# A change to a kernel

A Trainium2 kernel in Tile. Each change is traced through the code before it is run; then its result is given, and at the end why.

## The inputs

From the reference program:

~~~python
D_MODEL = 1024
BATCH = 1
SEQ = 1024
DEPTH = 1
DEC_BATCH = 8
DEC_SEQ = 1
PAST_LEN = 8192
PAGE_SIZE = 128
GLA_HEADS = 4
GLA_DK = D_MODEL // 2 // GLA_HEADS
GLA_DV = D_MODEL // GLA_HEADS
GLA_KEY_WIDTH = GLA_HEADS * GLA_DK
GLA_VAL_WIDTH = GLA_HEADS * GLA_DV
GATE_RANK = 16
GATE_TAU = 16.0
CHUNK = 64
POOL_WINDOWS = (2, 4, 8, 16)
POOL_GROUPS = 4
POOL_WIDTH = D_MODEL
POOL_GROUP_DIM = POOL_WIDTH // POOL_GROUPS
POOL_HIST = max(POOL_WINDOWS) - 1
N_MEM = 256
XA_HEADS = 4
XA_HEAD_DIM = D_MODEL // XA_HEADS
XA_WIDTH = XA_HEADS * XA_HEAD_DIM
N_BRANCH = 3
BRANCH_WIDTH = D_MODEL
EPS = 1e-6
SPLITS = (GLA_KEY_WIDTH, GLA_KEY_WIDTH, GLA_VAL_WIDTH, GLA_VAL_WIDTH, GATE_RANK,
          POOL_WIDTH, POOL_WIDTH, XA_WIDTH, XA_WIDTH, N_BRANCH * D_MODEL)
N_IN = sum(SPLITS)
kernel_name = 'gla_pool_xattn_hybrid_step'
_drawn_inputs = setup_inputs
def setup_inputs(seed: int = 0) -> dict:
    key = jax.random.key(seed)
    ks = jax.random.split(key, 24)
    f32 = jnp.float32
    nrm = lambda kk, shape, scale: jax.random.normal(kk, shape, f32) * scale
    return {
        'x_prompt': nrm(ks[0], (BATCH, SEQ, D_MODEL), 1.0),
        'x_sample': nrm(ks[1], (DEC_BATCH, DEC_SEQ, D_MODEL), 1.0),
        'mem_prompt': nrm(ks[2], (BATCH, N_MEM, D_MODEL), 1.0),
        'cache_mem_k': nrm(ks[3], (DEPTH, DEC_BATCH, N_MEM, XA_HEADS, XA_HEAD_DIM), 1.0),
        'cache_mem_v': nrm(ks[4], (DEPTH, DEC_BATCH, N_MEM, XA_HEADS, XA_HEAD_DIM), 1.0),
        'state_gla': nrm(ks[5], (DEPTH, DEC_BATCH, GLA_HEADS, GLA_DK, GLA_DV), 1.0),
        'state_pool': nrm(ks[6], (DEPTH, DEC_BATCH, POOL_HIST, POOL_WIDTH), 1.0),
        'w_in': nrm(ks[7], (DEPTH, D_MODEL, N_IN), D_MODEL ** -0.5),
        'w_a2': nrm(ks[8], (DEPTH, GATE_RANK, GLA_KEY_WIDTH), GATE_RANK ** -0.5),
        'b_a': nrm(ks[9], (DEPTH, GLA_KEY_WIDTH), 0.1),
        'gla_gain': 1.0 + nrm(ks[10], (DEPTH, GLA_VAL_WIDTH), 0.1),
        'pool_w': nrm(ks[11], (DEPTH, POOL_GROUPS, POOL_GROUP_DIM, POOL_GROUP_DIM), POOL_GROUP_DIM ** -0.5),
        'pool_scale': 1.0 + nrm(ks[12], (DEPTH, POOL_WIDTH), 0.1),
        'w_mk': nrm(ks[13], (DEPTH, D_MODEL, XA_WIDTH), D_MODEL ** -0.5),
        'w_mv': nrm(ks[14], (DEPTH, D_MODEL, XA_WIDTH), D_MODEL ** -0.5),
        'w_branch': nrm(ks[15], (DEPTH, N_BRANCH, BRANCH_WIDTH, D_MODEL), BRANCH_WIDTH ** -0.5),
        'w_out': nrm(ks[16], (DEPTH, D_MODEL, D_MODEL), D_MODEL ** -0.5),
        'norm_gain': 1.0 + nrm(ks[17], (DEPTH, D_MODEL), 0.1),
        'final_gain': 1.0 + nrm(ks[18], (D_MODEL,), 0.1),
    }
def setup_inputs(seed=0):
    import zlib
    import numpy as np
    out = dict(_drawn_inputs(seed))
    spreads = {}
    factors = {}
    for name, (base, spread) in spreads.items():
        noise = np.random.default_rng([zlib.crc32(name.encode()), seed]).standard_normal(out[name].shape)
        drawn = base * np.exp(spread * noise) if base else spread * noise
        out[name] = __import__('jax').numpy.asarray(drawn.astype(out[name].dtype))
    for name, factor in factors.items():
        out[name] = (out[name] * factor).astype(out[name].dtype)
    return out
~~~

## The kernel

This version passes the check below. Parts that the changes do not touch are left out, as marked.

~~~python
import math
from contextlib import ExitStack
import concourse.bass as bass
import concourse.tile as tile
from concourse import mybir
from concourse.masks import make_identity
from concourse._compat import with_exitstack
F32 = mybir.dt.float32
F32R = mybir.dt.float32r
I32 = mybir.dt.int32
U8 = mybir.dt.uint8
BF16 = mybir.dt.bfloat16
# ... lines 13 to 15 left out
P = 128
D = 1024
T = 1024
NS = 8
TT = T + NS
NK = D // P
NH = 4
DK = 128
DV = 256
NM = 256
EPS = 1e-6
TAU = 16.0
CH = ((0, 384), (384, 384), (768, 264))
HT = TT // 2
QT = HT // 2
CT = 256
GATE = 16
NE = 30
NR = 14
N_STEPS = 252
WINDOWS = (2, 4, 8, 16)
HIST = 15
O_Q, O_K, O_V, O_G, O_A, O_U, O_PG, O_XQ, O_XG, O_M = (
    0, 512, 1024, 2048, 3072, 3088, 4112, 5136, 6160, 7184)
EW = 1032
EXP_LN_SET = 6
@with_exitstack
def trunk_kernel(ctx: ExitStack, tc: tile.TileContext,
                 x_p, x_s, mem, ck, cv, st_gla, st_pool, w_in, w_a2, b_a, gla_gain,
                 pool_w, pool_scale, w_mk, w_mv, w_branch, w_out, norm_gain, final_gain,
                 y_p, y_s, o_mk, o_mv, o_gla_p, o_pool_p, o_gla_s, o_pool_s):
    nc = tc.nc
    x_p, x_s, mem = x_p[0], x_s[:, 0, :], mem[0]
    ck, cv, st_gla, st_pool = ck[0], cv[0], st_gla[0], st_pool[0]
    w_in, w_a2, b_a, gla_gain = w_in[0], w_a2[0], b_a[0], gla_gain[0]
    pool_w, pool_scale, w_mk, w_mv = pool_w[0], pool_scale[0], w_mk[0], w_mv[0]
    w_branch, w_out, norm_gain = w_branch[0], w_out[0], norm_gain[0]
    y_p, y_s = y_p[0], y_s[:, 0, :]
    o_mk, o_mv = (o[0, 0].rearrange("m h d -> m (h d)") for o in (o_mk, o_mv))
    o_gla_p, o_pool_p, o_gla_s, o_pool_s = o_gla_p[0, 0], o_pool_p[0, 0], o_gla_s[0], o_pool_s[0]
    nosync = mybir.DependencyInfo(mybir.DependencyClass.NoSync, mybir.DependencyReason.DATA)
    table = {"load": None, "others": [], "exps": [], "new": []}
    def exp_ln_table():
        load = nc.scalar.add_instruction(mybir.InstLoadActFuncSet(
            act_func_set_id=EXP_LN_SET, name=nc.get_next_instruction_name(), engine=nc.scalar.engine,
# ... lines 61 to 64 left out
    def act(out, x, func, **kw):
        i = nc.scalar.activation(out, x, func, **kw)
        if func in (AF.Sigmoid, AF.Silu):
            table["others"].append(i)
            for e in table["exps"]:
                tc.add_manual_dep(i.ins, e.ins.name, nosync, reason="table set")
        else:
            tc.add_manual_dep(i.ins, table["load"].ins.name, nosync, reason="table set")
            table["new"].append(i)
        return i
    def other_table():
        table["exps"], table["new"] = table["new"], []
    exp_ln_table()
    cp = ctx.enter_context(tc.tile_pool(name="cp", bufs=1))
    dr = ctx.enter_context(tc.tile_pool(name="dr", bufs=1, space=bass.MemoryType.DRAM))
# ... lines 80 to 86 stand in the diff
        return ps.tile([P, 512], F32, tag="pz", name="pz", bufs=2)
    def shaped(t, shape):
        n = math.prod(shape)
        t = t[:, :n]
        if len(shape) == 2:
            t = t.rearrange("p (a b) -> p a b", a=shape[0])
        elif len(shape) == 3:
            t = t.rearrange("p (a b c) -> p a b c", a=shape[0], b=shape[1])
        return t
    def E(shape, dt=F32, name="e"):
        return shaped(ep.tile([P, EW], dt, tag="e", name=name), shape)
    def R(shape, dt=F32, name="r"):
        return shaped(wk.tile([P, 512], dt, tag="ring", name=name, bufs=NR), shape)
    def RAW(name):
        return wk.tile([P, 4, CT], F32, tag="raw", name=name, bufs=3)
    def W2(name, dt=F32R):
        return wk.tile([P, 4, P], dt, tag="w2", name=name, bufs=10)
    def Q(name):
        return wk.tile([P, QT], F32, tag="q", name=name, bufs=5)
    def tiny(w, name="t", bufs=8):
        return wk.tile([P, 16], F32, tag="t", name=name, bufs=bufs)[:, :w]
    ident = cp.tile([P, P], F32, name="ident")
    make_identity(nc, ident)
    nmask = cp.tile([P, P], U8, name="nmask")
    mkf = R([P], name="mkf")
# ... lines 112 to 115 left out
    zeros = cp.tile([P, P], F32, name="zeros")
    nc.gpsimd.memset(zeros, 0.0)
    smask = cp.tile([P, CT], BF16, name="smask")
    nc.gpsimd.memset(smask, 1.0)
    nc.gpsimd.memset(smask.rearrange("p (c t) -> p c t", t=64)[:, :, 0:1], 0.0)
    epst = cp.tile([P, 4], F32, name="epst")
    nc.gpsimd.memset(epst[:, 1:2], 1.0)
    nc.gpsimd.memset(epst[:, 2:3], -0.5 * math.log(DK))
# ... lines 124 to 133 stand in the diff
    nc.gpsimd.iota(rci, pattern=[[1, 16]], base=1, channel_multiplier=0)
    rcf = tiny(16, "rcf")
    nc.vector.tensor_copy(rcf, rci)
    for g, w in enumerate(WINDOWS):
        nc.vector.tensor_scalar(rc[:, g, :], rcf, float(w), None, op0=ALU.min)
    nc.vector.reciprocal(rc, rc)
    sel = cp.tile([P, 4, NS], F32, name="sel")
    nc.gpsimd.memset(sel, 1.0)
    for g, w in enumerate(WINDOWS):
        nc.gpsimd.affine_select(out=sel[:120, g, :], in_=sel[:120, g, :], compare_op=ALU.is_ge, fill=0.0,
                                base=-(HIST + 1 - w), pattern=[[-HIST, NS]], channel_multiplier=1)
# ... lines 145 to 154 stand in the diff
    brs = [cp.tile([P, NK, NS], F32, name=f"brs{n}") for n in range(3)]
    als = cp.tile([P, NS], F32, name="als")
    S_XG, S_PG, S_G, S_XQ, S_Q, S_K, S_V, S_U = 0, 8, 16, 24, 32, 36, 40, 48
    def smp_of(j, n=1):
        return smp[:, NS * j:NS * (j + n)].rearrange("p (a b) -> p a b", a=n)
    nc.gpsimd.dma_start(out=o_pool_s[:, 0:HIST - 1, :], in_=st_pool[:, 1:HIST, :])
    def scratch(n, name, shape):
        return [dr.tile(list(shape), F32, name=f"{name}{i}") for i in range(n)]
    PAIR = (P, 4, HT)
    xq_scr, v_scr = scratch(NH, "xqs", (NS, 256)), scratch(NH, "vs", (NS, 256))
    acc_scr = [scratch(NK, f"acc{n}_", (P, TT)) for n in range(2)]
    mkv_scr = [scratch(NH, f"mkvs{o}", (P, 2, DV)) for o in range(2)]
    al_scr = scratch(2, "als", (P, HT))
    q_scr, k_scr, v_scr4, g_scr = (scratch(n, s, PAIR) for n, s in ((2, "qsc"), (2, "ksc"), (4, "vsc"), (4, "gsc")))
    u_scr, pg_scr, xq_raw, xg_scr = (scratch(4, s, PAIR) for s in ("usc", "pgsc", "xqsc", "xgsc"))
    m_scr = [scratch(4, f"msc{n}_", PAIR) for n in range(3)]
    br_scr = [scratch(4, f"brsc{n}_", (P, 2, T)) for n in range(3)]
    def split(dst_hi, dst_lo, src, scale=None):
        if scale is None:
# ... lines 174 to 178 left out
    def split_r(src, shape, name, scale=None):
        hi, lo = R(shape, F32R, name + "h"), R(shape, F32R, name + "l")
        split(hi, lo, src, scale)
        return hi, lo
# ... lines 183 to 186 left out
    def rstd_of(ssq, inv_n, parts=P):
        n = ssq.shape[-1]
        v = tiny(n, "rv")[:parts]
        r = tiny(n, "rr")[:parts]
        q = tiny(n, "rq")[:parts]
        nc.vector.tensor_scalar(v, ssq, inv_n, EPS, op0=ALU.mult, op1=ALU.add)
        act(r, v, AF.Ln)
        act(r, r, AF.Exp, scale=-0.5)
        nc.vector.tensor_tensor(q, r, r, op=ALU.mult)
        nc.vector.tensor_tensor(q, q, v, op=ALU.mult)
        nc.vector.tensor_scalar(q, q, -0.5, 1.5, op0=ALU.mult, op1=ALU.add)
        nc.vector.tensor_tensor(r, r, q, op=ALU.mult)
        return r
    xs_t = E([D], name="xs")[:NS]
    nc.sync.dma_start(out=xs_t, in_=x_s)
    x_t, memx = [], []
    def load_x(tb):
        x_t.append(E([D], name=f"x{tb}"))
# ... lines 205 to 218 stand in the diff
        def load(self):
            self.raw = []
            for i in range(2):
                raw = RAW("raw")
                nc.sync.dma_start(out=raw, in_=self.src.rearrange("(k p) n -> p k n", p=P)[:, 4 * i:4 * i + 4])
                self.raw.append(raw)
        def operands(self):
            lo, hi = self.raw
            a11, a12, a21, a22 = lo[:, :, :P], hi[:, :, :P], lo[:, :, P:], hi[:, :, P:]
            def of(x, y, op):
                s = wk.tile([P, 4, P], F32, tag="ws", name="ws", bufs=3)
                nc.vector.tensor_tensor(s, x, y, op=op)
                return s
            def parts(src, name):
# ... lines 233 to 235 left out
            yield parts(a11, "a11")
            yield parts(a12, "a12")
# ... lines 238 to 247 left out
    for off, dst, s0 in ((O_XG, xg_scr, S_XG), (O_PG, pg_scr, S_PG), (O_G, g_scr, S_G)):
        pairs += [Pair(cols_of(off + 2 * P * j), AF.Silu, dst[j], s0 + 2 * j) for j in range(4)]
    for off, dst, s0, n in ((O_XQ, xq_raw, S_XQ, 4), (O_Q, q_scr, S_Q, 2), (O_K, k_scr, S_K, 2),
                            (O_V, v_scr4, S_V, 4), (O_U, u_scr, S_U, 4)):
# ... lines 252 to 256 left out
    for i in range(NPAIR):
        seq += [(i, j) for j in range(1, 5)]
        if i + 1 < NPAIR:
            seq.append((i + 1, 0))
# ... lines 261 to 264 left out
    def prepare(n):
        while prep["n"] < min(n + 1, len(seq)):
# ... lines 267 to 270 left out
            left[i, j] = next(p.gen)
            if j == 2 and i + 1 < NPAIR:
                pairs[i + 1].load()
            prep["n"] += 1
# ... lines 275 to 280 stand in the diff
            t = PZ()
            for j in range(2):
                for a in range(2):
                    k = 2 * k2 + j
# ... lines 285 to 318 stand in the diff
            if k % 2 == 0:
                h.append(E([2, HT], name=f"h{i}{k}"))
            t = PX()
            for j in range(4):
                nc.tensor.transpose(t[:, j * P:(j + 1) * P], xt[j][:, k * P:(k + 1) * P], ident)
            dst = h[k // 2][:, k % 2, :512]
            if k % 2:
                nc.scalar.activation(dst, t, AF.Copy, scale=ngain[:, k:k + 1])
            else:
                nc.vector.tensor_scalar(dst, t, ngain[:, k:k + 1], None, op0=ALU.mult)
    def sample_columns(ts, i, h):
        tv = ts.rearrange("p (k b) -> p k b", b=NS)
        for k2 in range(4):
            nc.vector.tensor_tensor(h[k2][:, :, 512:HT], tv[:, 2 * k2:2 * k2 + 2, 4 * i:4 * i + 4],
                                    ngain[:, 2 * k2:2 * k2 + 2, None].to_broadcast([P, 2, 4]), op=ALU.mult)
    def gate_half(i, h):
        al = R([512], name="al")
        for c in range(2):
            t = PZ()
# ... lines 338 to 360 left out
    def run_product(n):
# ... lines 362 to 417 left out
        else:
            for c in product(p.x, n, False):
                dst = piece(p.e2, 1, c)
                if p.func is not None:
                    act(dst, p.x[c][:, :QT], p.func)
                else:
                    nc.scalar.activation(dst, p.x[c][:, :QT], AF.Copy)
                if c:
                    s = None
                    if p.s0 is not None:
                        s = smp[:, NS * p.s0 + 4:NS * p.s0 + 12].rearrange("p (a b) -> p a b", b=4)
                    store(p.e2, slice(1, 3), s)
                yield
    def chunk_of(scr, c):
        return scr[:, c // 2:4:2, (c % 2) * CT:(c % 2 + 1) * CT]
    def br_chunk(n, h, c):
        return br_scr[n][h][:, :, c * CT:(c + 1) * CT]
    def loaded(src, shape, name):
        t = R(shape, name=name)
        nc.sync.dma_start(out=t, in_=src)
        return t
    def perm(ap):
        return ap.rearrange("p (j r) -> p r j", j=4)[:, 0:2, :]
# ... lines 441 to 458 stand in the diff
            for i in range(2):
                cs = slice(j * P, (j + 1) * P)
                mm3(t[:, j * NM:(j + 1) * NM], xh[:, i, cs], xl[:, i, cs], mh[:, i], ml[:, i], i == 0, i == 1)
        nm = tiny(2, "nm")
        nc.vector.tensor_reduce(nm, t.rearrange("p (j m) -> p j m", j=2), axis=AX.X, op=ALU.max, negate=True)
        p = R([2, NM], name="p")
        sm = tiny(2, "sm")
        for j in range(2):
            act(p[:, j], t[:, j * NM:(j + 1) * NM], AF.Exp, bias=nm[:, j:j + 1], accum_out=sm[:, j:j + 1])
        nc.vector.reciprocal(sm, sm)
        for j in range(2):
            nc.vector.tensor_scalar(p[:, j], p[:, j], sm[:, j:j + 1], None, op0=ALU.mult)
        cross["p", h, c] = p
    def cross_weights(h, c):
        p = cross["p", h, c]
        t = PZ()
        for a in range(2):
# ... lines 476 to 485 stand in the diff
            for a in range(2):
                mm3(t[:, i * CT:(i + 1) * CT], vh[:, a, cs], vl[:, a, cs], ph[:, a], pl_[:, a], a == 0, a == 1)
        nc.vector.tensor_tensor(g, t.rearrange("p (i t) -> p i t", i=2), g, op=ALU.mult)
        nc.gpsimd.dma_start(out=br_chunk(2, h, c), in_=g)
    def cross_sample(h):
        xs = tiny(16, "xs").rearrange("p (i b) -> p i b", i=2)
        nc.gpsimd.tensor_scalar(xs, smp_of(S_XQ + 2 * h, 2), 1.0 / 16.0, None, op0=ALU.mult)
        t = PZ()
        for i in range(2):
            nc.tensor.transpose(t[:NS, i * P:(i + 1) * P], xs[:, i], ident)
        qn = R([DV], name="qn")
        nc.scalar.activation(qn[:NS], t[:NS, :DV], AF.Copy)
        nc.gpsimd.dma_start(out=xq_scr[h], in_=qn[:NS])
        yield
        sc = wk.tile([P, 16], F32, tag="sc", name="sc", bufs=2)
        for b2 in range(4):
            qb = R([2, DV], name="qb")
            nc.gpsimd.dma_start(out=qb, in_=xq_scr[h][2 * b2:2 * b2 + 2].partition_broadcast(P))
            for bb in range(2):
                b = 2 * b2 + bb
                kc = loaded(ck[b, :, h, :].rearrange("(a p) d -> p a d", p=P), [2, DV], "kc")
                for a in range(2):
                    nc.vector.tensor_tensor_reduce(kc[:, a, :], kc[:, a, :], qb[:, bb, :],
                                                   scale=1.0, scalar=0.0, op0=ALU.mult, op1=ALU.add,
                                                   accum_out=sc[:, a * NS + b:a * NS + b + 1])
            yield
        yield
        t = PZ()
        for a in range(2):
            nc.tensor.transpose(t[:NS, a * P:(a + 1) * P], sc[:, a * NS:(a + 1) * NS], ident)
        nm = tiny(1, "nm")[:NS]
        nc.vector.tensor_reduce(nm, t[:NS, :NM], axis=AX.X, op=ALU.max, negate=True)
        p = R([NM], name="ps")[:NS]
        sm = tiny(1, "sm")[:NS]
        act(p, t[:NS, :NM], AF.Exp, bias=nm, accum_out=sm)
        nc.vector.reciprocal(sm, sm)
        nc.vector.tensor_scalar(p, p, sm, None, op0=ALU.mult)
        yield
        yield
        t = PZ()
        for a in range(2):
            nc.tensor.transpose(t[:, a * NS:(a + 1) * NS], p[:, a * P:(a + 1) * P], ident[:NS, :NS])
# ... lines 528 to 545 stand in the diff
            nc.tensor.transpose(t[:, i * P:(i + 1) * P], cs[:, i * P:(i + 1) * P], ident)
        for i in range(2):
# ... lines 548 to 559 stand in the diff
        def memory(n):
            if n % 4 == 0:
                cross_memory(n // 4)
        def weights(n):
            cross_weights(n // 4, n % 4)
# ... lines 565 to 578 stand in the diff
                        yield
        for _ in samples:
            yield
    def chain_of(gens):
        for g in gens:
            yield from g
    gla = {}
    def gate_exps(t, w, h, z, m):
        nc.scalar.activation(z, t, AF.Abs, bias=bav[:, h:h + 1])
        nc.vector.tensor_scalar(m, t, bav[:, h:h + 1], 0.0, op0=ALU.add, op1=ALU.min)
# ... lines 589 to 600 stand in the diff
        b, z = bz[:, 0], bz[:, 1]
        gate_exps(t[:, :CT], CT, h, z, b)
        nc.vector.tensor_tensor_scan(b, smask, b, 0.0, op0=ALU.mult, op1=ALU.add)
        bl = b.rearrange("p (c e t) -> p c e t", e=2, t=64)[:, :, :, 63]
        dec = wk.tile([P, 4], F32, tag="dec", name="dec", bufs=3)
        d2 = dec.rearrange("p (c e) -> p c e", e=2)
        act(d2, bl, AF.Exp, scale=1.0 / TAU)
        decp = wk.tile([P, 2], F32, tag="decp", name="decp", bufs=3)
        nc.vector.tensor_tensor(decp, d2[:, :, 0], d2[:, :, 1], op=ALU.mult)
        blp = wk.tile([P, 4], F32, tag="blp", name="blp", bufs=2)
        blp2 = blp.rearrange("p (c e) -> p c e", e=2)
        nc.gpsimd.tensor_copy(blp2[:, :, 1], bl[:, :, 1])
        nc.gpsimd.tensor_tensor(blp2[:, :, 0], bl[:, :, 0], bl[:, :, 1], op=ALU.add)
        k, q = kq[:, 0], kq[:, 1]
        kiqi = R([2, CT], name="kiqi")
        ki, qi = kiqi[:, 0], kiqi[:, 1]
        act(z, b, AF.Exp, scale=1.0 / TAU, bias=lnq_c)
        nc.vector.tensor_tensor(q, q, z, op=ALU.mult)
        q4, qi4 = (x.rearrange("p (a e t) -> p a e t", e=2, t=64) for x in (q, qi))
        nc.gpsimd.tensor_copy(qi4[:, :, 0], q4[:, :, 0])
        nc.gpsimd.tensor_tensor(qi4[:, :, 1], q4[:, :, 1], d2[:, :, 0:1].to_broadcast([P, 2, 64]), op=ALU.mult)
        act(z, b, AF.Exp, scale=-1.0 / TAU)
        nc.vector.tensor_tensor(ki, k, z, op=ALU.mult)
        nc.vector.tensor_tensor(z.rearrange("p (c t) -> p c t", t=64), blp[:, :, None].to_broadcast([P, 4, 64]),
                                b.rearrange("p (c t) -> p c t", t=64), op=ALU.subtract)
        act(z, z, AF.Exp, scale=1.0 / TAU)
        nc.vector.tensor_tensor(k, k, z, op=ALU.mult)
# ... lines 628 to 635 stand in the diff
        t = PZ()
        nc.tensor.matmul(t[0:64, 0:P], lhsT=ki[:, 0:64], rhs=qi, start=True, stop=True)
        nc.tensor.matmul(t[64:P, 0:P], lhsT=ki[:, 64:P], rhs=qd, start=True, stop=True)
        nc.tensor.transpose(t[:, P:2 * P], kt, ident)
        for i in range(2):
            nc.tensor.transpose(t[:, (2 + i) * P:(3 + i) * P], v[:, i, cs], ident)
        nc.vector.copy_predicated(t[:, 0:P], nmask, zeros)
        gla["w", h, pr] = split_r(t, [512], "akv")
    def gla_recur(h, pr):
        c, cs = pr // 2, slice((pr % 2) * P, (pr % 2 + 1) * P)
        hi, lo = gla["w", h, pr]
        _, kiqi, decp = gla["g", h, c]
        st = gla.get(("st", h))
        t = PZ()
# ... lines 650 to 652 left out
        if st is not None:
            nc.tensor.matmul(to, lhsT=kiqi[:, 1, cs], rhs=st, start=False, stop=True)
        s2 = wk.tile([P, DV], F32, tag="st", name="st", bufs=2)
        if st is None:
            nc.vector.tensor_copy(s2, td)
        else:
            nc.vector.scalar_tensor_tensor(s2, st, decp[:, pr % 2:pr % 2 + 1], td, op0=ALU.mult, op1=ALU.add)
        gla["st", h] = s2
        if pr == 7:
            nc.gpsimd.dma_start(out=o_gla_p[h], in_=s2)
        if pr % 2 == 0:
            sq = wk.tile([P, 2], F32, tag="sq", name="sq", bufs=3)
            gla["o", h, c] = R([2, DV], name="on"), sq
        on, sq = gla["o", h, c]
        nc.scalar.activation(on[:, pr % 2], to, AF.Copy)
        nc.scalar.activation(to, to, AF.Square, accum_out=sq[:, pr % 2:pr % 2 + 1])
        if pr % 2:
# ... lines 670 to 678 stand in the diff
                nc.tensor.transpose(t[:, i * CT + j * P:i * CT + (j + 1) * P], on[:, j, i * P:(i + 1) * P], ident)
        for i in range(2):
            nc.vector.scalar_tensor_tensor(g[:, i], t[:, i * CT:(i + 1) * CT], ggain[:, 2 * h + i:2 * h + i + 1], g[:, i],
                                           op0=ALU.mult, op1=ALU.mult)
        nc.gpsimd.dma_start(out=br_chunk(0, h, c), in_=g)
    def gla_sample(h):
        t = PZ()
        for i in range(2):
            nc.tensor.transpose(t[:NS, i * P:(i + 1) * P], smp_of(S_V + 2 * h + i)[:, 0], ident)
        vs = R([DV], name="vs")
        nc.scalar.activation(vs[:NS], t[:NS, :DV], AF.Copy)
        nc.gpsimd.dma_start(out=v_scr[h], in_=vs[:NS])
        yield
        t = PZ()
        nc.tensor.matmul(t[:, :NS], lhsT=w2[:, h * P:(h + 1) * P], rhs=als, start=True, stop=True)
        z, m = tiny(NS, "gz"), tiny(NS, "gm")
        gate_exps(t[:, :NS], NS, h, z, m)
        dec = wk.tile([P, NS], F32, tag="as", name="as", bufs=2)
        act(dec, m, AF.Exp, scale=1.0 / TAU)
        for i in range(2):
            nc.gpsimd.tensor_scalar(qm[:, 4 * i:4 * i + 4, i], smp_of(S_Q + h)[:, 0, 4 * i:4 * i + 4], DK ** -0.5, None,
# ... lines 700 to 726 stand in the diff
        yield
        t = PZ()
        for i in range(2):
            nc.tensor.transpose(t[:, i * P:(i + 1) * P], os_[:, i * P:(i + 1) * P], ident)
        for i in range(2):
            nc.vector.scalar_tensor_tensor(perm8(brs[0][:, 2 * h + i]), perm(t[:, i * P:(i + 1) * P]),
                                           ggain[:, 2 * h + i:2 * h + i + 1], perm8(smp_of(S_G + 2 * h + i)[:, 0]),
                                           op0=ALU.mult, op1=ALU.mult)
        yield
# ... lines 736 to 742 stand in the diff
            ph, pc = divmod(n - 1, 4)
            if n + 1 < N:
                gla_gates(*divmod(n + 1, 4))
                yield
            if n < N:
                gla_within(h, 2 * c)
# ... lines 749 to 765 stand in the diff
    def pool_steps():
        for g, w in enumerate(WINDOWS):
            raw = loaded(pool_w[g].rearrange("(k p) n -> p k n", p=P), [2, DV], "pwr")
            pw = split_r(raw, [2, DV], "pw")
            hist = R([DV], name="hist")
            nc.sync.dma_start(out=hist[:NS * HIST], in_=st_pool.rearrange("b j c -> (b j) c")[:, g * DV:(g + 1) * DV])
            us = smp_of(S_U + 2 * g, 2)
            t = PZ()
# ... lines 774 to 778 left out
            f = tiny(16, "f8").rearrange("p (i b) -> p i b", i=2)
            ds = wk.tile([P, 2, NS], F32, tag="ds", name="ds", bufs=2)
            nc.vector.tensor_tensor(f, t[:, :2 * NS].rearrange("p (i b) -> p i b", i=2), us, op=ALU.add)
            nc.vector.scalar_tensor_tensor(ds, f, 1.0 / w, us, op0=ALU.mult, op1=ALU.subtract)
            hr = R([DV], name="hr")
            nc.scalar.activation(hr[:NS], t[:NS, P:3 * P], AF.Copy)
            nc.gpsimd.dma_start(out=o_pool_s[:, HIST - 1, g * DV:(g + 1) * DV], in_=hr[:NS])
            yield
            diffs = {}
            def windows(c):
                n = HALO + CT
                c0 = (c % 2) * CT
                diff = R([2, CT], name="df")
                for i in range(2):
# ... lines 793 to 798 left out
                    if c % 2:
                        nc.sync.dma_start(out=u, in_=u_scr[g][:, row, c0 - HALO:c0 + CT])
                    else:
                        nc.sync.dma_start(out=u[:, HALO:], in_=u_scr[g][:, row, c0:c0 + CT])
                    if c == 3:
                        if i == 0:
                            diffs["tail"] = []
                        diffs["tail"].append(u)
                    s, step = u, 1
                    while step < w:
                        s2 = R([n], name="sw")
                        lo = 2 * step - 1
                        nc.vector.tensor_tensor(s2[:, lo:n], s[:, lo:n], s[:, lo - step:n - step], op=ALU.add)
                        s, step = s2, 2 * step
                    u0 = 0
                    if c == 0:
                        u0 = 16
                        f = tiny(16, "f")
                        nc.vector.tensor_tensor(f, s[:, HALO:HALO + 16], rc[:, g, :], op=ALU.mult)
# ... lines 818 to 827 stand in the diff
                    for k in range(2):
                        mm3(t[:, i * CT:(i + 1) * CT], pw[0][:, k, cs], pw[1][:, k, cs], dh[:, k], dl[:, k], k == 0, k == 1)
                for i in range(2):
                    nc.vector.scalar_tensor_tensor(gt[:, i], t[:, i * CT:(i + 1) * CT], pscale[:, 2 * g + i:2 * g + i + 1],
                                                   gt[:, i], op0=ALU.mult, op1=ALU.mult)
                nc.gpsimd.dma_start(out=br_chunk(1, g, c), in_=gt)
            windows(0)
            t = PZ()
            for i in range(2):
                for k in range(2):
                    nc.tensor.matmul(t[:, i * NS:(i + 1) * NS], lhsT=raw[:, k, i * P:(i + 1) * P], rhs=ds[:, k],
                                     start=k == 0, stop=k == 1)
            for i in range(2):
                nc.vector.scalar_tensor_tensor(brs[1][:, 2 * g + i], t[:, i * NS:(i + 1) * NS],
                                               pscale[:, 2 * g + i:2 * g + i + 1], smp_of(S_PG + 2 * g + i)[:, 0],
                                               op0=ALU.mult, op1=ALU.mult)
# ... lines 844 to 856 left out
    mem = mem_units()
# ... lines 858 to 864 left out
    def fill():
        s = state["slot"] = state["slot"] + 1
        if s % 2 == 0:
            next(mem, None)
        due = STEPS * (s - FIRST) // (LAST - FIRST)
        while state["done"] < due and next(steps, "end") != "end":
            state["done"] += 1
    def emit(n):
        prepare(n + AHEAD)
        if seq[n] == (12, 1):
# ... lines 875 to 883 stand in the diff
        nc.tensor.transpose(ts[:, k * NS:(k + 1) * NS], xs_t[:, k * P:(k + 1) * P], ident[:NS, :NS])
    tss = wk.tile([P, 64], F32, tag="tss", name="tss", bufs=1)
    nc.vector.tensor_copy(tss, ts[:, :64])
    sample_columns(tss, 0, hA)
    prepare(0)
# ... lines 889 to 901 stand in the diff
    for k in range(2):
        nc.vector.tensor_tensor(hA[k], hB[k], hA[k], op=ALU.subtract)
        t2.append(E([2, HT], name="t2"))
# ... lines 905 to 907 left out
    next(mem)
# ... lines 909 to 911 left out
    next(mem)
# ... lines 913 to 916 left out
    next(mem)
# ... lines 918 to 929 left out
    def branch_k(n, k):
        hi, lo = E([2, HT], F32R, name=f"bh{n}"), E([2, HT], F32R, name=f"bl{n}")
        for hf in range(2):
            raw = loaded(br_scr[n][k // 2][:, k % 2, 512 * hf:512 * hf + 512], [512], "brr")
# ... lines 934 to 938 left out
    def fetch(u):
        o, n, d = units[u]
        raw = RAW("wbr").rearrange("p a b -> p (a b)").rearrange("p (k n) -> p k n", k=NK)
# ... lines 942 to 965 left out
    def w_out_unit(k, hf):
        raw = loaded(w_out[k * P:(k + 1) * P, 512 * hf:512 * hf + 512], [512], "wor")
# ... lines 968 to 978 left out
    for u, (o, n, d) in enumerate(units):
# ... lines 980 to 984 left out
        ts = [PX() for _ in CH]
# ... lines 986 to 989 left out
        for t, (c0, cw) in zip(ts, CH):
            cs = slice(c0, c0 + cw)
# ... lines 992 to 1013 left out
    for tb in order:
# ... lines 1015 to 1020 left out
        sq = tiny(4, "sq")[:m]
        parts = [(0, 512, 512), (512, 1024, 256 if tb == order[-1] else 512)]
# ... lines 1023 to 1036 left out
        dst = y_p[tb * P:(tb + 1) * P] if tb < 8 else y_s
# ... lines 1038 to 1048 left out
def kernel(**inputs):
# ... lines 1050 to 1056 left out
    for name in _INS:
        a = _np.ascontiguousarray(inputs[name])
        arrays[f"in_{name}_dram"] = a
        args.append(nc.dram_tensor(f"in_{name}_dram", a.shape, _mybir.dt.from_np(a.dtype), kind="ExternalInput").ap())
    for i, (shape, dtype) in enumerate(_OUTS):
        dt = _mybir.dt.from_np(_np.dtype(dtype))
        args.append(nc.dram_tensor(f"out_{i}_dram", shape, dt, kind="ExternalOutput").ap())
# ... lines 1064 to 1067 left out
~~~

## The check

Each version is built for the chip and then run in the instruction-level simulator with its race detector on. The run must end, and the outputs must be finite and agree with the reference within bounds. A version can fail by a data race, a semaphore race, a deadlock, NaN or inf, wrong values, a read of memory that it has not written, or a refusal by the build. The simulator fills memory that was never written with NaN and refuses most reads of bytes that still belong to an earlier tile. Tile gives a tile its slot at its first write; tiles of one tag take their slots in the order in which the code first writes them, while other ready work may be reordered; a deadlock over slots is found when the kernel is built. The race detector takes semaphore waits and drains, with what follows from them, as order. Queue order serves between TensorE's matmuls and transposes, except in the row-tile case below; on another engine it does not order a compute instruction's write after an earlier compute instruction's read, whatever the distance. It also counts as data races, when nothing orders them, two engines on one PSUM bank and 32-partition quadrant, reads included; two matmuls from different row tiles of one tiling mode into one bank and quadrant; and two Pool instructions in which different Q7 cores both read or both write the same 16 partitions, the cores being counted from each operand's start partition. A wait on an engine's compute instruction covers its earlier compute instructions. Most reads of SBUF or PSUM bytes last written under another tensor's name are refused, padding included.

## Change 1, to the kernel above

~~~diff
--- before.py
+++ after.py
@@ -80,7 +80,7 @@
     ep = ctx.enter_context(tc.tile_pool(name="ep", bufs=NE))
     wk = ctx.enter_context(tc.tile_pool(name="wk", bufs=1))
     ps = ctx.enter_context(tc.tile_pool(name="ps", bufs=1, space=bass.MemoryType.PSUM))
-    ctx.enter_context(tc.manual_schedule(engines={nc.tensor.engine}))
+    ctx.enter_context(tc.manual_schedule(engines={nc.tensor.engine, nc.sync.engine}))
     def PX():
         return ps.tile([P, 512], F32, tag="px", name="px", bufs=6)
     def PZ():
@@ -124,10 +124,10 @@
     one_c, lnq_c = epst[:, 1:2], epst[:, 2:3]
     vec = cp.tile([P, 32], F32, name="vec")
     with nc.allow_non_contiguous_dma(reason="small per-channel vectors"):
-        nc.gpsimd.dma_start(out=vec[:, 0:8], in_=norm_gain.rearrange("(k p) -> p k", p=P))
-        nc.gpsimd.dma_start(out=vec[:, 8:16], in_=gla_gain.rearrange("(k p) -> p k", p=P))
-        nc.gpsimd.dma_start(out=vec[:, 16:24], in_=pool_scale.rearrange("(k p) -> p k", p=P))
-        nc.gpsimd.dma_start(out=vec[:, 24:28], in_=b_a.rearrange("(k p) -> p k", p=P))
+        nc.scalar.dma_start(out=vec[:, 0:8], in_=norm_gain.rearrange("(k p) -> p k", p=P))
+        nc.scalar.dma_start(out=vec[:, 8:16], in_=gla_gain.rearrange("(k p) -> p k", p=P))
+        nc.scalar.dma_start(out=vec[:, 16:24], in_=pool_scale.rearrange("(k p) -> p k", p=P))
+        nc.scalar.dma_start(out=vec[:, 24:28], in_=b_a.rearrange("(k p) -> p k", p=P))
     ngain, ggain, pscale, bav = vec[:, 0:8], vec[:, 8:16], vec[:, 16:24], vec[:, 24:28]
     rc = cp.tile([P, 4, 16], F32, name="rc")
     rci = tiny(16, "rci").bitcast(I32)
@@ -145,10 +145,10 @@
         nc.gpsimd.affine_select(out=sel[:120, g, :], in_=sel[:120, g, :], compare_op=ALU.is_ge, fill=0.0,
                                 base=HIST - 1, pattern=[[HIST, NS]], channel_multiplier=-1)
     pm = cp.tile([P, 2, NS, 32], F32, name="pm")
-    nc.gpsimd.memset(pm, 0.0)
+    nc.vector.memset(pm, 0.0)
     qm = pm[:, 0]
     w2 = cp.tile([P, 512], F32, name="w2")
-    nc.gpsimd.memset(w2, 0.0)
+    nc.vector.memset(w2, 0.0)
     ssq = cp.tile([P, 16], F32, name="ssq")
     nc.vector.memset(ssq, 1.0)
     smp = cp.tile([P, 57 * NS], F32, name="smp")
@@ -205,14 +205,12 @@
         nc.sync.dma_start(out=x_t[tb], in_=x_p[tb * P:(tb + 1) * P, :])
     for tb in range(4):
         load_x(tb)
-    for a in range(2):
-        memx.append(E([D], name=f"memx{a}"))
-        nc.sync.dma_start(out=memx[a], in_=mem[a * P:(a + 1) * P, :])
     wa = R([NK, 32], name="wa")
-    nc.gpsimd.memset(wa, 0.0)
-    nc.sync.dma_start(out=wa[:, :, :GATE], in_=w_in[:, O_A:O_A + GATE].rearrange("(k p) n -> p k n", p=P))
-    for j in range(4):
-        nc.sync.dma_start(out=w2[32 * j:32 * j + GATE], in_=w_a2)
+    nc.vector.memset(wa, 0.0)
+    def small_loads():
+        nc.sync.dma_start(out=wa[:, :, :GATE], in_=w_in[:, O_A:O_A + GATE].rearrange("(k p) n -> p k n", p=P))
+        for j in range(4):
+            nc.sync.dma_start(out=w2[32 * j:32 * j + GATE], in_=w_a2)
     class Pair:
         def __init__(self, src, func, dst, s0):
             self.src, self.func, self.dst, self.s0 = src, func, dst, s0
@@ -275,6 +273,10 @@
     pairs[0].load()
     for tb in range(4, 8):
         load_x(tb)
+    small_loads()
+    for a in range(2):
+        memx.append(E([D], name=f"memx{a}"))
+        nc.sync.dma_start(out=memx[a], in_=mem[a * P:(a + 1) * P, :])
     memT = []
     def mem_transposed():
         for k2 in range(NK // 2):
@@ -285,34 +287,42 @@
                     nc.tensor.transpose(t[:, j * NM + a * P: j * NM + (a + 1) * P], memx[a][:, k * P:(k + 1) * P], ident)
             memT.append(R([2, NM], name="memT"))
             nc.vector.tensor_copy(memT[k2].rearrange("p j m -> p (j m)"), t)
+    def mem_weights(n):
+        h, o = divmod(n, 2)
+        raw = [R([2, DV], name="wm") for _ in range(4)]
+        for i in range(4):
+            nc.sync.dma_start(out=raw[i], in_=(w_mk, w_mv)[o][i * 256:(i + 1) * 256, h * DV:(h + 1) * DV]
+                              .rearrange("(k p) n -> p k n", p=P))
+        return raw
     def mem_units():
-        for h in range(NH):
-            for o, (w, dst) in enumerate(((w_mk, o_mk), (w_mv, o_mv))):
-                raw = [R([2, DV], name="wm") for _ in range(4)]
-                for i in range(4):
-                    nc.sync.dma_start(out=raw[i], in_=w[i * 256:(i + 1) * 256, h * DV:(h + 1) * DV]
-                                      .rearrange("(k p) n -> p k n", p=P))
-                for a in range(2):
-                    t = PZ()
-                    for k in range(NK):
-                        nc.tensor.matmul(t[:, :DV], lhsT=memT[k // 2][:, k % 2, a * P:(a + 1) * P],
-                                         rhs=raw[k // 2][:, k % 2], start=k == 0, stop=k == NK - 1)
-                    m = Q("mkv")[:, :DV]
-                    nc.scalar.activation(m, t[:, :DV], AF.Copy)
-                    nc.gpsimd.dma_start(out=dst[a * P:(a + 1) * P, h * DV:(h + 1) * DV], in_=m)
-                    nc.gpsimd.dma_start(out=mkv_scr[o][h][:, a], in_=m)
-                    yield
+        ahead = mem_weights(0)
+        yield
+        for n in range(2 * NH):
+            h, o = divmod(n, 2)
+            raw, ahead = ahead, mem_weights(n + 1) if n + 1 < 2 * NH else None
+            for a in range(2):
+                t = PZ()
+                for k in range(NK):
+                    nc.tensor.matmul(t[:, :DV], lhsT=memT[k // 2][:, k % 2, a * P:(a + 1) * P],
+                                     rhs=raw[k // 2][:, k % 2], start=k == 0, stop=k == NK - 1)
+                m = Q("mkv")[:, :DV]
+                nc.scalar.activation(m, t[:, :DV], AF.Copy)
+                nc.gpsimd.dma_start(out=(o_mk, o_mv)[o][a * P:(a + 1) * P, h * DV:(h + 1) * DV], in_=m)
+                nc.gpsimd.dma_start(out=mkv_scr[o][h][:, a], in_=m)
+                yield
     hA, hB = [], []
-    def norm_rows(ts, cols, parts=P):
+    def norm_rows(ts, cols):
         for j, x in enumerate(ts):
+            m = x.shape[0]
             jk = E([D], name="junk")
-            nc.scalar.activation(jk[:parts], x, AF.Square, accum_out=ssq[:parts, cols + j:cols + j + 1])
-        r = rstd_of(ssq[:parts, cols:cols + len(ts)], 1.0 / D, parts)
+            nc.scalar.activation(jk[:m], x, AF.Square, accum_out=ssq[:m, cols + j:cols + j + 1])
+        r = rstd_of(ssq[:, cols:cols + len(ts)], 1.0 / D)
         for j, x in enumerate(ts):
+            m = x.shape[0]
             if j % 2:
-                nc.scalar.activation(x, x, AF.Copy, scale=r[:, j:j + 1])
+                nc.scalar.activation(x, x, AF.Copy, scale=r[:m, j:j + 1])
             else:
-                nc.vector.tensor_scalar(x, x, r[:, j:j + 1], None, op0=ALU.mult)
+                nc.vector.tensor_scalar(x, x, r[:m, j:j + 1], None, op0=ALU.mult)
     def half_transposed(i, h):
         xt = x_t[4 * i:4 * i + 4]
         for k in range(NK):
@@ -441,18 +451,21 @@
     def perm8(ap):
         return ap.rearrange("p (i j) -> p i j", i=2)
     cross = {}
+    def cross_load(h):
+        cross["raw", h] = [loaded(mkv_scr[o][h], [2, DV], "mkv") for o in range(2)]
     def cross_memory(h):
-        mk = loaded(mkv_scr[0][h], [2, DV], "mk")
-        mv = loaded(mkv_scr[1][h], [2, DV], "mv")
+        mk, mv = cross["raw", h]
         t = PZ()
         for i in range(2):
             for a in range(2):
                 nc.tensor.transpose(t[:, i * NM + a * P:i * NM + (a + 1) * P], mk[:, a, i * P:(i + 1) * P], ident)
         cross["mk", h] = split_r(t.rearrange("p (i m) -> p i m", i=2), [2, NM], "mkT")
         cross["mv", h] = split_r(mv, [2, DV], "mvs")
+    def cross_queries(h, c):
+        raw = loaded(chunk_of(xq_raw[h], c), [2, CT], "xq")
+        cross["q", h, c] = split_r(raw, [2, CT], "xqs", 1.0 / 16.0)
     def cross_scores(h, c):
-        raw = loaded(chunk_of(xq_raw[h], c), [2, CT], "xq")
-        xh, xl = split_r(raw, [2, CT], "xqs", 1.0 / 16.0)
+        xh, xl = cross["q", h, c]
         mh, ml = cross["mk", h]
         t = PZ()
         for j in range(2):
@@ -476,10 +489,11 @@
             for j in range(2):
                 nc.tensor.transpose(t[:, (2 * a + j) * P:(2 * a + j + 1) * P], p[:, j, a * P:(a + 1) * P], ident)
         cross["pT", h, c] = split_r(t.rearrange("p (a t) -> p a t", a=2), [2, CT], "pT")
+        cross["g", h, c] = loaded(chunk_of(xg_scr[h], c), [2, CT], "xg")
     def cross_values(h, c):
         ph, pl_ = cross["pT", h, c]
         vh, vl = cross["mv", h]
-        g = loaded(chunk_of(xg_scr[h], c), [2, CT], "xg")
+        g = cross["g", h, c]
         t = PZ()
         for i in range(2):
             cs = slice(i * P, (i + 1) * P)
@@ -528,18 +542,21 @@
         tv = t[:, :2 * NS].rearrange("p (a i j) -> p a i j", a=2, i=2)
         for i in range(2):
             nc.vector.tensor_copy(pm[:, :, 4 * i:4 * i + 4, i], tv[:, :, i, :])
-        yield
-        yield
-        t = PZ()
-        for n, b in enumerate((0, 1, 2, 3, 4, 5, 6, 7)):
-            vc = loaded(cv[b, :, h, :].rearrange("(a p) d -> p a d", p=P), [2, DV], "vc")
-            j, i = b % 4, b // 4
-            for a in range(2):
-                nc.tensor.matmul(t[32 * j:32 * j + 32, :DV], lhsT=pm[:, a, b, :], rhs=vc[:, a, :],
-                                 start=i == 0 and a == 0, stop=i == 1 and a == 1)
+        def own_values(j):
+            return [loaded(cv[j + 4 * i, :, h, :].rearrange("(a p) d -> p a d", p=P), [2, DV], "vc") for i in range(2)]
+        ahead = own_values(0)
+        yield
         cs = R([DV], name="cs")
-        nc.scalar.activation(cs, t[:, :DV], AF.Copy)
-        yield
+        for j in range(4):
+            vc, ahead = ahead, own_values(j + 1) if j < 3 else None
+            t = PZ()
+            rows = slice(32 * j, 32 * j + 32)
+            for i in range(2):
+                for a in range(2):
+                    nc.tensor.matmul(t[rows, :DV], lhsT=pm[:, a, j + 4 * i, :], rhs=vc[i][:, a, :],
+                                     start=i == 0 and a == 0, stop=i == 1 and a == 1)
+            nc.scalar.activation(cs[rows], t[rows, :DV], AF.Copy)
+            yield
         yield
         t = PZ()
         for i in range(2):
@@ -548,12 +565,6 @@
             nc.vector.tensor_tensor(perm8(brs[2][:, 2 * h + i]), perm(t[:, i * P:(i + 1) * P]),
                                     perm8(smp_of(S_XG + 2 * h + i)[:, 0]), op=ALU.mult)
         yield
-    def staggered(n, fs):
-        for s in range(n + max(lag for _, lag in fs)):
-            for f, lag in fs:
-                if 0 <= s - lag < n:
-                    f(s - lag)
-                    yield
     def cross_steps():
         def scores(n):
             cross_scores(n // 4, n % 4)
@@ -565,14 +576,20 @@
         def values(n):
             cross_values(n // 4, n % 4)
         samples = chain_of(cross_sample(h) for h in range(NH))
+        cross_load(0)
         for s in range(16 + 3):
             if s % 4 == 0 and s < 16:
                 memory(s)
-                yield
+            if s < 16:
+                cross_queries(s // 4, s % 4)
+                if s % 4 == 0:
+                    yield
             for f, lag in ((scores, 1), (weights, 2), (values, 3)):
                 if 0 <= s - lag < 16:
                     f(s - lag)
                     yield
+            if s % 4 == 3 and s < 15:
+                cross_load(s // 4 + 1)
             if s >= 4:
                 for _ in range(4):
                     if next(samples, "end") != "end":
@@ -589,12 +606,15 @@
         act(z, z, AF.Exp, scale=-1.0)
         act(z, z, AF.Ln, bias=one_c)
         nc.vector.tensor_tensor(m, m, z, op=ALU.subtract)
-    def gla_gates(h, c):
+    def gla_load(h, c):
         alc = wk.tile([P, CT], F32, tag="alc", name="alc", bufs=2)
         nc.sync.dma_start(out=alc, in_=al_scr[c // 2][:, (c % 2) * CT:(c % 2 + 1) * CT])
         kq = R([2, CT], name="kq")
         for j, scr in enumerate((k_scr, q_scr)):
             nc.sync.dma_start(out=kq[:, j], in_=scr[h // 2][:, 2 * (h % 2) + c // 2, (c % 2) * CT:(c % 2 + 1) * CT])
+        gla["in", h, c] = alc, kq
+    def gla_gates(h, c):
+        alc, kq = gla["in", h, c]
         t = PZ()
         nc.tensor.matmul(t[:, :CT], lhsT=w2[:, h * P:(h + 1) * P], rhs=alc, start=True, stop=True)
         bz = R([2, CT], name="bz")
@@ -628,8 +648,6 @@
         gla["g", h, c] = kq, kiqi, decp
     def gla_within(h, pr):
         c, cs = pr // 2, slice((pr % 2) * P, (pr % 2 + 1) * P)
-        if pr % 2 == 0:
-            gla["v", h, c] = loaded(chunk_of(v_scr4[h], c), [2, CT], "v")
         v = gla["v", h, c]
         kq, kiqi, _ = gla["g", h, c]
         kt, qd, ki, qi = (x[:, cs] for x in (kq[:, 0], kq[:, 1], kiqi[:, 0], kiqi[:, 1]))
@@ -670,9 +688,13 @@
             r = rstd_of(sq, 1.0 / DV)
             for j in range(2):
                 nc.scalar.activation(on[:, j], on[:, j], AF.Copy, scale=r[:, j:j + 1])
+    def gla_values(h, c):
+        gla["v", h, c] = loaded(chunk_of(v_scr4[h], c), [2, CT], "v")
+    def gla_gate(h, c):
+        gla["gg", h, c] = loaded(chunk_of(g_scr[h], c), [2, CT], "gg")
     def gla_out(h, c):
         on, _ = gla["o", h, c]
-        g = loaded(chunk_of(g_scr[h], c), [2, CT], "gg")
+        g = gla["gg", h, c]
         t = PZ()
         for i in range(2):
             for j in range(2):
@@ -700,27 +722,29 @@
                                     op0=ALU.mult)
         yield
         ks = smp_of(S_K + h)[:, 0]
-        t = PZ()
-        for b2 in range(4):
-            s0 = loaded(st_gla[2 * b2:2 * b2 + 2, h].rearrange("b k v -> k b v"), [2, DV], "s0")
+        def states(j):
+            s0 = loaded(st_gla[j::4, h].rearrange("b k v -> k b v"), [2, DV], "s0")
             vb = R([2, DV], name="vb")
-            nc.gpsimd.dma_start(out=vb, in_=v_scr[h][2 * b2:2 * b2 + 2].partition_broadcast(P))
-            for bb in range(2):
-                b = 2 * b2 + bb
-                nc.scalar.activation(s0[:, bb], s0[:, bb], AF.Copy, scale=dec[:, b:b + 1])
-                nc.vector.scalar_tensor_tensor(s0[:, bb], vb[:, bb], ks[:, b:b + 1], s0[:, bb], op0=ALU.mult, op1=ALU.add)
-            nc.gpsimd.dma_start(out=o_gla_s[2 * b2:2 * b2 + 2, h].rearrange("b k v -> k b v"), in_=s0)
-            for bb in range(2):
-                b = 2 * b2 + bb
-                j, i = b % 4, b // 4
-                nc.tensor.matmul(t[32 * j:32 * j + 32, :DV], lhsT=qm[:, b, :], rhs=s0[:, bb, :],
-                                 start=i == 0, stop=i == 1)
-            if b2 == 1:
-                yield
+            nc.gpsimd.dma_start(out=vb, in_=v_scr[h][j::4].partition_broadcast(P))
+            for i in range(2):
+                b = j + 4 * i
+                nc.scalar.activation(s0[:, i], s0[:, i], AF.Copy, scale=dec[:, b:b + 1])
+                nc.vector.scalar_tensor_tensor(s0[:, i], vb[:, i], ks[:, b:b + 1], s0[:, i], op0=ALU.mult, op1=ALU.add)
+            nc.gpsimd.dma_start(out=o_gla_s[j::4, h].rearrange("b k v -> k b v"), in_=s0)
+            return s0
+        ahead = states(0)
+        yield
         os_ = R([DV], name="os")
         sq = tiny(1, "sqs")
-        nc.scalar.activation(os_, t[:, :DV], AF.Copy)
-        nc.scalar.activation(t[:, :DV], t[:, :DV], AF.Square, accum_out=sq)
+        for j in range(4):
+            s0, ahead = ahead, states(j + 1) if j < 3 else None
+            t = PZ()
+            rows = slice(32 * j, 32 * j + 32)
+            for i in range(2):
+                nc.tensor.matmul(t[rows, :DV], lhsT=qm[:, j + 4 * i, :], rhs=s0[:, i, :], start=i == 0, stop=i == 1)
+            nc.scalar.activation(os_[rows], t[rows, :DV], AF.Copy)
+            nc.scalar.activation(t[rows, :DV], t[rows, :DV], AF.Square, accum_out=sq[rows])
+            yield
         r = rstd_of(sq, 1.0 / DV)
         nc.scalar.activation(os_, os_, AF.Copy, scale=r)
         yield
@@ -736,7 +760,10 @@
     def gla_steps():
         samples = chain_of(gla_sample(h) for h in range(NH))
         N = 16
+        gla_load(0, 0)
+        gla_load(0, 1)
         gla_gates(0, 0)
+        gla_values(0, 0)
         yield
         for n in range(N + 1):
             h, c = divmod(n, 4)
@@ -749,17 +776,24 @@
                 yield
             if n > 0:
                 gla_recur(ph, 2 * pc + 1)
+                gla_gate(ph, pc)
                 yield
             if n < N:
                 gla_within(h, 2 * c + 1)
                 yield
+                if n + 2 < N:
+                    gla_load(*divmod(n + 2, 4))
+                if n + 1 < N:
+                    gla_values(*divmod(n + 1, 4))
                 gla_recur(h, 2 * c)
                 yield
             if n > 0:
                 gla_out(ph, pc)
                 yield
-            if n >= 2 and next(samples, "end") != "end":
-                yield
+            if n >= 2:
+                for _ in range(2):
+                    if next(samples, "end") != "end":
+                        yield
         for _ in samples:
             yield
     HALO = 16
@@ -818,10 +852,9 @@
                         nc.vector.tensor_tensor(diff[:, i, :16], f, u[:, HALO:HALO + 16], op=ALU.subtract)
                     nc.vector.scalar_tensor_tensor(diff[:, i, u0:], s[:, HALO + u0:], 1.0 / w, u[:, HALO + u0:],
                                                    op0=ALU.mult, op1=ALU.subtract)
-                diffs[c] = split_r(diff, [2, CT], "df")
+                diffs[c] = split_r(diff, [2, CT], "df") + (loaded(chunk_of(pg_scr[g], c), [2, CT], "pg"),)
             def mixed(c):
-                dh, dl = diffs[c]
-                gt = loaded(chunk_of(pg_scr[g], c), [2, CT], "pg")
+                dh, dl, gt = diffs[c]
                 t = PZ()
                 for i in range(2):
                     cs = slice(i * P, (i + 1) * P)
@@ -875,9 +908,7 @@
             exp_ln_table()
         for _ in run_product(n):
             fill()
-    mem_transposed()
-    norm_rows(x_t[:4], 0)
-    norm_rows([xs_t], 8, NS)
+    norm_rows(x_t[:4] + [xs_t], 0)
     half_transposed(0, hA)
     ts = PZ()
     for k in range(NK):
@@ -889,13 +920,15 @@
     for k in range(2):
         operand("11", k, hA[k])
     gate_half(0, hA)
-    norm_rows(x_t[4:], 4)
+    norm_rows(x_t[4:], 8)
     prepare(1)
     for k in range(2):
         operand("21", k, hA[k + 2])
     half_transposed(1, hB)
     sample_columns(tss, 1, hB)
     gate_half(1, hB)
+    mem_transposed()
+    next(mem)
     emit(0)
     next(mem)
     t2 = []
~~~

### Trace

1. Hunks, in order.
 - `manual_schedule` gains `nc.sync.engine`: the SP queue keeps code order.
 - Four `vec` loads move from gpsimd to scalar.
 - Memsets of `pm`, `w2` and `wa` move to vector.
 - `small_loads` and the `memx` loads come later (tag "e", 30 slots).
 - `mem_units` prefetches a unit (tag "ring", 14 slots); `mem_transposed` moves after `gate_half(1, hB)`.
 - `norm_rows` uses `x.shape[0]`; `ssq` columns become 0..4 and 8..11.
 - Cross loads (`mkv`, `xq`, `xg`) move ahead.
 - `cross_sample` and `gla_sample` go by residue j, one "pz" tile each; `staggered` is removed.
 - GLA loads move ahead (`alc`, `kq`, `v`, `gg`); samples are drawn twice per trip.
 - Pool's `pg` load joins `diffs`.

2. Moved memsets and vec loads. `nc.vector.memset(w2, 0.0)` precedes the `w2[32 * j:32 * j + GATE]` loads in trace order and overlaps them, so Tile orders them. `wa` is the same; both are SBUF. `vec` goes out on the ACT queue, a plain copy with no cast, which the Trainium skill lists among the transfers HWDGE takes. No byte loses its writer.

3. `norm_rows`. Trip one has x0..x3 and `xs_t` of 8 rows: `accum_out=ssq[:8, 4:5]`. `rstd_of(ssq[:, 0:5])` reads rows 8..127 of column 4. Are they written? `nc.vector.memset(ssq, 1.0)` writes all 16 columns. The second call uses columns 8..11, and `r[:m, j:j+1]` matches the rows of x. Finite and right.

4. "e" slots. Before `memx`, xs and x0..x7 are 9; `memx` makes 11. By `gate_half(1, hB)`: x4..7, memx 2, hA 4, hB 4 and operand tiles, below 30 if each `operand` takes a pair. The memx transposes precede `emit(0)` on TensorE, so the two leave before the products need space.

5. `mem_units`. The first `next(mem)` loads 4 tiles and yields; trip n=0 takes them and loads 4 more; trip 7 loads none. Ring: memT 4 + raw 4 + ahead 4 = 12 of 14. The matmuls use loads already queued, so the later four cannot block them. `mkv_scr[o][h]` is still written whole (a=0,1) before `cross_load` reads it.

6. GLA ring, middle trip n. At entry: kq and kiqi of n, kq(n+1) or its kiqi pending, v(n), akv 2, on(n-1), kiqi(n-1): 8. Gates add bz and kiqi (10, then 9); within adds 2 (11); the odd recur frees 3 and gg adds 1 (9); within makes 11, then kq(n) and v(n) go (9); load and values make 11; `on` makes 12. A gla sample holds at most `ahead` and `os_` between steps: 14. Inside a sample step: 8 + s0, next s0, vb, os_ = 12. It fits 14. `alc` has 2 buffers: `gla_load(n+2)` follows gates n+1, so alc(n) is read already. Keys: loads 0 and 1 first, then n+2 up to 15; values 0, then n+1; gates read "in" after it is set.

7. Cross ring, s=4. Live: mk 2, mv 2, q(3) 2, p(2), pT(1) 2, g(1), raw 2: 12. `cross_memory` frees raw mk by transposes, then writes mkT 2 (13), mvs hi (14), and lo would be the 15th while raw mv is still read. Is it a cycle? `scores(3)` on TensorE needs only q(3), mk(0) and a "pz" tile; none waits for mvs lo. Its matmuls end the reads of q(3) and mk(0), releasing four slots, and tag order concerns first writes only. The queued `xq` waits behind, but scores(3) does not need it. No cycle.

8. Cross s=7: a sample holds `cs` and two `vc`. After scores(6): mk 2, mv 2, q(7) 2, p(5), p(6), pT(4) 2, g(4), and 3 = 14. `weights(5)` frees p(5); pT hi fills 14; lo waits for `values(4)`, whose matmuls need pT(4), mv and the second "pz" slot. These are ready, so pT(4) goes. `xg` then gets the other slot of pT(4). `cross_load(2)` needs two more slots; sample step j=3 has its `vc` already loaded and frees them. Each stall ends in TensorE work already fed.

9. SP head-of-line against `RAW`. Pair i+1's load sits on SP at `j == 2`; with 3 "raw" slots its second half waits until pair i's operands have last read one of pair i's two raw tiles. Could a step matmul inside a product wait for a load behind it? That depends on `AHEAD`, whose line is left out, and on how far loads lead. Most loads now lead their use by a step or more; the printed lines show no closed cycle.

10. `gla_sample` values. `st_gla[j::4, h]` gives samples j and j+4; `b = j + 4 * i` indexes dec and ks alike. The matmul writes rows 32j..32j+31 (qm has 32 columns), start at i=0 and stop at i=1. The copy and Square read only those rows; `sq[rows]` fills 128 rows over four trips before `rstd_of(sq)`. The Trainium skill makes clearing of the written bits per bank and written quadrant, so one quadrant per tile accumulates properly. TensorE and ScalarE share the tile under Tile's bank tracking. `o_gla_s[j::4, h]` covers all eight.

11. `cross_sample`: `vc[i]` is sample j+4i against `pm[:, a, j + 4 * i, :]`, four matmuls, start and stop once each; `cs[rows]` fills all 128 rows before the transposes. `pm` columns 2..31 stay zero from the memset. GLA also writes `pm[:, 0]`, only columns 0..1.

12. Step count. gla sample yields go 5 to 9 and cross sample 12 to 15: 16 + 12 = 28 more, while `N_STEPS = 252` stays. `fill` paces by `STEPS` with an `"end"` test and no clamp on `due`. What runs the remainder is in left-out lines; nothing printed drops it. `staggered` has no printed caller.

13. Pool: `split_r(...) + (loaded(...),)` is a 3-tuple and `mixed` unpacks three. One extra ring tile per pending window.

14. Weighing: no value, bank or unwritten-read fault is found. The riskiest access is SP in code order over a ring that touches 14 (steps 6 to 8), closed by `xh, xl = cross["q", h, c]` and its like, which feed TensorE from loads already queued. The forecast is a pass, with a slot deadlock as the main remaining risk.

Verdict before the run: it passes the check (chance of passing: 66 in 100).

### Result

The version deadlocked.

~~~text
DeadlockException: Deadlock detected!
Tile xqsl_7118 (needed by I-7120, InstTensorScalarPtr from kernel.py::178) is waiting for a slot of tag 'ring' of pool 'wk' (bufs=14); all of that tag's slots are held by cs_7085, mkTh_6603, mkTl_6604, mvsh_5566, mvsh_6607, mvsl_5567, mvsl_6608, pTh_6933, pTl_6934, vc_7086, vc_7088, xg_6937, xq_7115, xqsh_7117.
Tile pz_7213 (needed by I-7214, InstMatmult from kernel.py::184) is waiting for a slot of tag 'pz' (without tag= or offset=, a tile's tag is its name) of pool 'ps' (bufs=2); all of that tag's slots are held by pz_7121, pz_7160.
Tile s3h_7271 (needed by I-7273, InstActivation from kernel.py::174) is waiting for a slot of tag 'w2' of pool 'wk' (bufs=10); all of that tag's slots are held by a12h_7096, a12l_7097, a22h_7055, a22l_7056, s1h_7228, s1l_7229, s2h_7175, s2l_7176, s4h_7014, s4l_7015.
If the tiles on a line above must be live at the same time, raise bufs= for their tag or give some of them another tag.
  line 1097, in kernel: with _tile.TileContext(nc) as tc:
~~~

## Trying a fix

Step 8 looked at this kind of stall at s=7 and assumed a free "pz" slot for `values`. By the sample's 15 yields, the held `cs` and two `vc` fit s=14: four draws in each of trips 4 to 13 make 40, the third sample's tenth. The ring holds mkT(3) 2, mvs(2) 2, mvs(3) 2, pT(11) 2, xg(11), cs, vc 2, and xq and xqsh of chunk 14: all 14. `xqsl_7118` waits. TensorE goes on: scores(13) fills pz_7121 and weights(12) fills pz_7160, but their outputs need ring slots after `xqsl`. values(11), which would free pT, xg and mvs(2), then finds no slot for pz_7213. The "w2" line is products queued behind it. The change set this off by putting `cross_queries` ahead of the stages, with samples now keeping `vc` loads ahead. The repair here issues the stage that frees slots before those that take them. `memory` and `cross_load` also take slots early and move too; a larger `NR` would need unproven space.

~~~diff
--- before.py
+++ after.py
@@ -579,4 +579,8 @@
         cross_load(0)
         for s in range(16 + 3):
+            for f, lag in ((values, 3), (weights, 2), (scores, 1)):
+                if 0 <= s - lag < 16:
+                    f(s - lag)
+                    yield
             if s % 4 == 0 and s < 16:
                 memory(s)
@@ -585,14 +589,10 @@
                 if s % 4 == 0:
                     yield
-            for f, lag in ((scores, 1), (weights, 2), (values, 3)):
-                if 0 <= s - lag < 16:
-                    f(s - lag)
-                    yield
-            if s % 4 == 3 and s < 15:
-                cross_load(s // 4 + 1)
             if s >= 4:
                 for _ in range(4):
                     if next(samples, "end") != "end":
                         yield
+            if s % 4 == 3 and s < 15:
+                cross_load(s // 4 + 1)
         for _ in samples:
             yield
~~~

values(11) now precedes chunk 14's new ring tiles and needs one "pz" slot. Between trips the cross stages hold 10, or 12 across a head change. The worst point is the draw at s=13, where `cs` is a fifteenth tile; its "pz" tile holds one slot, and values(11) takes the other and frees pT and mvs(2). Every query still leads its scores by a trip, and the yields keep their number. A stall in left-out phases after this one is the remaining risk. Chance of passing: 73 in 100.

The patched version passed the check.

The run confirms that this build no longer deadlocks and its outputs agree; the patched version was not run on a chip. The patch cures the fault: the stages, now ahead of `cross_queries`, let `values` free its tiles before the next queries take theirs. The loads keep a lead, though its length changes: `cross_load` now stands three steps ahead of `memory`, where it stood four for heads 2 and 3 and none for head 1. The moves of `memory` and `cross_load` were not run alone, so neither is proven needed.

## Why change 1 failed

The rule, stated with the check, is that tiles of one tag are first written in code order, so a full PSUM tile cannot drain into a ring tile queued behind a blocked one. Before the change `cross_scores` wrote its own query halves. Chunk 14's halves were then written a trip later, with `values(11)` already ahead of them on TensorE, and no sample kept `vc` tiles loaded for a later draw.

On a chip. The build stops while the instructions are being ordered, so no program exists and nothing reaches a chip.

The trace in hindsight. Step 8 went wrong in its last sentence, "Each stall ends in TensorE work already fed". At s=7 its "These are ready" holds: the blocked tile there is the second half of `pT`, `p(6)` is already written, and only one pz tile before values is undrained. It is a query half, blocked in a later trip, that puts two undrained pz tiles before values.

It also stopped at s=7, where the old head's `mvs` is gone. Running the draws on shows the bad trip: 15 yields per sample at four per trip put `cs` and a `vc` pair in the ring after s=13, just when s=14 still holds two heads' `mvs`. At s=6 neither is present and at s=10 only the `vc` pair is.

Step 7 holds at s=4: `scores(3)` itself frees four ring slots, so no pz tile has to drain into a ring tile behind `mvs` lo. It is no proof for the other trips. Step 12 miscounts too: `gla_sample` goes from 6 yields to 10, not 5 to 9, and the old `cross_sample` has 13 yields, so four heads add 16 + 8 = 24, not 28. Step 14's closure rests on step 8.

To carry over. When a change writes tiles of a shared tag ahead of their use, check, at the trip where every overlapping lifetime meets, that the instruction freeing a slot can get its PSUM slot too, and that draining the PSUM tiles before it needs no slot queued behind the blocked one.
